# A change to a kernel

A Trainium2 kernel in raw Bass. Each change is traced through the code before it is run; then its result is given, and at the end why.

## The inputs

From the reference program:

~~~python
D_MODEL = 1024
BATCH = 1
SEQ = 256
DEPTH = 2
N_A_LAYERS = DEPTH // 2
N_B_LAYERS = DEPTH - N_A_LAYERS
CONV_WIDTH = 3
D_FF = 2816
N_HEADS = 8
QK_NOPE_DIM = 128
QK_ROPE_DIM = 64
V_HEAD_DIM = 128
Q_LORA_RANK = 512
KV_LORA_RANK = 256
ROPE_THETA = 10000.0
RMS_EPS = 1e-6
Q_BLOCK = 128
DEPTH_2 = 1
GRID_W = 64
CTX_LEN = 256
N_MIXERS = 3
EPS = 1e-6
D_FF_2 = 4 * D_MODEL
N_DIRS = 2
GLA_HEADS = 4
GLA_DK = D_MODEL // 2
GLA_DV = D_MODEL
GLA_HK = GLA_DK // GLA_HEADS
GLA_HV = GLA_DV // GLA_HEADS
GLA_IN = 2 * GLA_DK + 2 * GLA_DV
GLA_GATE_RANK = 16
GLA_TAU = 16.0
GLA_CHUNK = 64
MLSTM_HEADS = 4
MLSTM_INNER = 2 * D_MODEL
MLSTM_HD = MLSTM_INNER // MLSTM_HEADS
MLSTM_QKV_BLOCK = 4
MLSTM_N_BLOCKS = MLSTM_INNER // MLSTM_QKV_BLOCK
MLSTM_CONV = 4
MLSTM_CHUNK = 64
POOL_WINDOWS = (2, 4, 8, 16)
POOL_GROUP = D_MODEL // len(POOL_WINDOWS)
_drawn_inputs = setup_inputs
def setup_inputs(seed=0):
    out = dict(first_inputs(seed))
    for name, value in second_inputs(seed + 1).items():
        if name != "x":
            out[name + "_2"] = value
    return out
def setup_inputs(seed=0):
    import zlib
    import numpy as np
    out = dict(_drawn_inputs(seed))
    spreads = {}
    factors = {'b_mix_norm': 8.0,
     'b_q_norm': 8.0,
     'kv_in_norm': 8.0,
     'kv_norm': 8.0,
     'ffn_norm': 3.268,
     'final_norm': 2.715,
     'ada_b_2': 3.254,
     'norm1_g_2': 6.989,
     'norm2_g_2': 19.681,
     'gla_b_a_2': 6.241,
     'gla_g_head_2': 8.0,
     'final_g_2': 7.732}
    for name, (base, spread) in spreads.items():
        noise = np.random.default_rng([zlib.crc32(name.encode()), seed]).standard_normal(out[name].shape)
        drawn = base * np.exp(spread * noise) if base else spread * noise
        out[name] = jnp.asarray(drawn.astype(out[name].dtype))
    for name, factor in factors.items():
        out[name] = (out[name] * factor).astype(out[name].dtype)
    return out
~~~

## The kernel

This version passes the check below. Parts that the changes do not touch are left out, as marked.

~~~python
from contextlib import ExitStack, contextmanager
import numpy as np
import concourse.bass as bass
from concourse import mybir
F32 = mybir.dt.float32
F32R = mybir.dt.float32r
ALU = mybir.AluOpType
ACT = mybir.ActivationFunctionType
AX = mybir.AxisListType
P = 128
T = 256
D = 1024
DC = D // P
FF = 2816
FC = FF // P
HEADS = 8
HP = HEADS // 2
RQ = 512 // P
RK = 256 // P
GH = 4
CH = 64
MC = 4096 // P
# ... lines 23 to 26 left out
RING = 4
LEAD = 3
BLK = 8
PHASES = [("mix_in", 3 * DC), ("mix_out", DC), ("up0", 2 * FC), ("down0", 3 * DC), ("dkv", 4), ("dq", 4),
          ("ukv", 4), ("uq", 8), ("attn_out", DC), ("up1", 2 * FC), ("down1", 3 * DC),
# ... lines 32 to 37 stand in the diff
                  ("b_gate", 8), ("b_ada", 48), ("c", 8), ("c_ctx", 8), ("conv_mix", 3 * DC),
                  ("conv0", 3 * 2 * FC), ("conv1", 3 * 2 * FC)]:
    VEC[_name] = sum(n for _, n in VEC.values()), _n
NVEC = sum(n for _, n in VEC.values())
CST = {}
for _name, _n in [("ones", P), ("ident", P), ("mask_f", 3 * P), ("mask_b", 3 * P)]:
    CST[_name] = sum(n for _, n in CST.values()), _n
NCST = sum(n for _, n in CST.values())
ROT = {}
for _name, _n in [("mask_s", 3 * P), ("cos_q", T), ("sin_q", T), ("cos_a", T), ("sin_a", T), ("cos_b", T), ("sin_b", T)]:
    ROT[_name] = sum(n for _, n in ROT.values()), _n
NROT = sum(n for _, n in ROT.values())
class Counts:
    def __init__(self, eng):
        self.eng, self.n, self.i, self.per, self.start = eng, {}, None, {}, {}
    def value(self, sem, extra=0):
        n = self.n.get(sem.name, 0) + extra
        if self.i is None or not self.per.get(sem.name):
            return n
        return self.i * self.per[sem.name] + n
    def slot_value(self, u):
        n = u // RING + 1
# ... lines 60 to 62 left out
    def take(self, sem, by=1):
        self.n[sem.name] = self.n.get(sem.name, 0) + by
        self.eng.wait_ge(sem, self.value(sem))
    def sig(self, ins, sem, by=1):
        self.n[sem.name] = self.n.get(sem.name, 0) + by
        ins.then_inc(sem, by)
# ... lines 69 to 72 left out
    def loop(self, times, per):
        with self.eng.Fori(0, times) as i:
            self.i, self.start = i, dict(self.n)
            self.per = {s if s == "unit" else s.name: k for s, k in per.items()}
            yield i
        for name in {*self.n, *self.per}:
            k = self.n.get(name, 0) - self.start.get(name, 0)
            assert k == self.per.get(name, 0), (name, k, self.per.get(name, 0))
            self.n[name] = self.start.get(name, 0) + k * times
        self.i, self.per = None, {}
def at(t, k):
    return t[:, k * T:(k + 1) * T] if isinstance(k, int) else t[:, bass.ds(k * T, T)]
def program(nc, stream, xT, ctxT, vec, cst, rot, wa1, wa2, ada, out):
    ctx = ExitStack()
    def sb(name, cols, dt=F32, stack=ctx, rows=P):
        return stack.enter_context(nc.sbuf_tensor(name, [rows, cols], dt))
    with ctx:
        raw = sb("raw", RING * D)
        whi = sb("whi", RING * D, F32R)
        wlo = sb("wlo", RING * D, F32R)
        h = sb("h", DC * T)
        vt = sb("vt", NVEC)
# ... lines 95 to 97 left out
        rstd = sb("rstd", T)
        root = sb("root", T)
        ssum = sb("ssum", 2 * T)
        sq = sb("sq", 2 * T)
        mod = sb("mod", 64)
        gmod = sb("gmod", 3 * DC)
# ... lines 104 to 116 left out
        yhi = sb("yhi", FC * T, F32R, stage)
        ylo = sb("ylo", FC * T, F32R, stage)
# ... lines 119 to 125 left out
        ohi = sb("ohi", HEADS * T, F32R, stage)
        olo = sb("olo", HEADS * T, F32R, stage)
# ... lines 128 to 146 left out
        sm = sb("sm", 3 * 3 * P, F32, stage)
        mx = sb("mx", 3 * 8, F32, stage)
# ... lines 149 to 157 left out
        zhi = sb("zhi", DC * T, F32R, stage)
        zlo = sb("zlo", DC * T, F32R, stage)
# ... lines 160 to 178 left out
        mhi = sb("mhi", MC * T, F32R, stage)
        mlo = sb("mlo", MC * T, F32R, stage)
# ... lines 181 to 183 left out
        ps = [ctx.enter_context(nc.psum_tensor(f"ps{i}", [P, 512], F32)) for i in range(8)]
        STAT = ps[4]
        named = {}
        def ev(name):
            if name not in named:
                named[name] = ctx.enter_context(nc.semaphore(name))
            return named[name]
        raw_ready = [ev(f"raw_ready{i}") for i in range(RING)]
        hi_ready = ev("hi_ready")
        lo_ready = [ev(f"lo_ready{i}") for i in range(RING)]
        pe_units = ev("pe_units")
        tile_read = ev("tile_read")
        xhi_ready = ev("xhi_ready")
        x_ready = ev("x_ready")
# ... lines 198 to 208 left out
        y_ready = ev("y_ready")
        a_ready = ev("a_ready")
        seq_dve = ev("seq_dve")
        def col(name, k=0):
            return vt[:, VEC[name][0] + k:VEC[name][0] + k + 1]
# ... lines 214 to 222 left out
        def _(sp):
            def load_group(first, done):
                for j in range(RING):
                    if done is not None:
                        sp.wait_ge(lo_ready[j], done)
                    sp.dma_start(raw[:, j * D:(j + 1) * D], stream[first + j]).then_inc(raw_ready[j], 16)
            sp.dma_start(h[:, :], xT).then_inc(ev("x_loaded"), 16)
            sp.dma_start(vt[:, :], vec).then_inc(ev("tables"), 16)
# ... lines 231 to 235 left out
            with sp.Fori(0, UNITS // RING - 1) as g:
                load_group(g * RING + RING, g + 1)
# ... lines 238 to 242 left out
        def _(pool):
            c = Counts(pool)
            added = ev("ada_added")
            def weighted(b, scalar, acc):
                dst = ada_acc[:, acc * D:(acc + 1) * D]
                pool.wait_ge(ev("sc_ready"), 1)
                c.sig(pool.tensor_tensor(ada_p[:, :], ada_w[:, b * D:(b + 1) * D], scalar.to_broadcast([P, D]),
                                         ALU.mult), added)
# ... lines 251 to 261 stand in the diff
                for b in range(2):
                    pool.dma_start(ada_w[:, b * D:(b + 1) * D], ada[s * DC + b]).then_inc(ev(f"ada_ready{b}"), 16)
# ... lines 264 to 273 left out
                with c.loop(DC // 2 - 1, {added: 4 * len(accs), ev("ada_ready0"): 16, ev("ada_ready1"): 16}) as i:
# ... lines 275 to 279 left out
            def times(t, factor):
                return pool.tensor_tensor(t, t, factor, ALU.mult)
            for d in range(2):
# ... lines 283 to 287 left out
                first, second = (gk, gq) if d == 0 else (gq, gk)
                times(by_head(qk[d])[:, :, 0:P], by_head(first)[:, :, 0:P])
                times(by_head(qk[d])[:, :, P:T], by_head(second)[:, :, P:T])
                pool.wait_ge(ev("factors"), n + 3)
                times(kw[d][:, :].rearrange("p (m c t) -> p m c t", m=GH, c=2),
                      gk[:, :].rearrange("p (m c t) -> p m c t", m=GH, c=4)[:, :, d::2, :])
                pool.wait_ge(ev("factors"), n + 4)
                times(qf[d][:, :], gq[:, :]).then_inc(ev("decayed"), 1)
        @block.tensor
        def _(pe):
# ... lines 298 to 300 left out
            def tile_free(n, lag):
                if c.i is not None:
                    pe.wait_ge(tile_read, c.i * tiles_per[0] + (n - lag + 1))
                elif n - lag + 1 > 0:
                    pe.wait_ge(tile_read, n - lag + 1)
            def slot_of_next_unit():
                u = c.n.get("unit", 0)
# ... lines 308 to 314 stand in the diff
                    for b in range(sizes[j % len(sizes)]):
                        t, k = tile[0] + blk // K, blk % K
                        if k == 0:
                            tile_free(t, lag)
                        dst = ps[t % lag][:, 0:T]
# ... lines 320 to 325 stand in the diff
                        blk += 1
                    c.sig(last, pe_units)
# ... lines 328 to 340 stand in the diff
                        w = slice(slot * D + half * 512, slot * D + (half + 1) * 512)
                        for tk in range(2):
                            t = tile[0] + 2 * pair + tk
                            dst = ps[t % RING][:, :]
                            tok = slice(k * T + tk * P, k * T + (tk + 1) * P)
                            if first:
                                tile_free(t, RING)
                            pe.matmul(dst, hi[:, tok], whi[:, w], start=first, stop=False)
# ... lines 349 to 356 stand in the diff
            roots_besides = [0]
            def stat_of(pieces, width=T):
                c.n["root_ready"] = c.n.get("stat_ready", 0) + roots_besides[0]
                c.again(root_ready)
                for k, piece in enumerate(pieces):
                    last = pe.matmul(STAT[:, 0:width], ones, piece, start=(k == 0), stop=(k == len(pieces) - 1))
# ... lines 363 to 366 left out
            def ada_sums(s, acc, at_col):
                pe.wait_ge(ev("ada_piece"), s + 1)
                for m in range(DC):
                    last = pe.matmul(ps[7][:, at_col * DC + m:at_col * DC + m + 1],
                                     ada_acc[:, acc * D + m * P:acc * D + (m + 1) * P], ones[:, 0:1],
                                     start=True, stop=True)
                last.then_inc(ev("ada_summed"), 1)
            pe.wait_ge(ev("tables"), 32)
            units(3 * DC, DC, xhi, xlo, chunks=x_ready, then=stat, after=1)
            units(DC, DC, yhi, ylo, chunks=y_ready)
            units(4, DC, xhi, xlo, chunks=x_ready, then=stat)
# ... lines 378 to 385 stand in the diff
            ada_sums(1, 1, 7)
            pe.wait_ge(ev("kv_squares"), 1)
# ... lines 388 to 391 left out
            units(2, RK, khi, klo)
            moving([[(k, n, k == 0, k == RK - 1) for n in range(2)] for k in range(RK)], khi, klo)
            pe.wait_ge(ev("q_latent"), 1)
            units(8, RQ, chi, clo)
            def scores(hd):
# ... lines 397 to 399 left out
                for q in range(2):
                    o = ps[hd % 2][:, q * P:q * P + (q + 1) * P]
                    keys = (q + 1) * P
                    pe.matmul(o, qn[:, hd * T + q * P:hd * T + (q + 1) * P], kn[:, hd * T:hd * T + keys],
                              start=True, stop=False)
                    last = pe.matmul(o, qr[:, hd // 2 * T + q * P:hd // 2 * T + (q + 1) * P],
                                     kr[:, hd % 2 * T:hd % 2 * T + keys], start=False, stop=True)
                last.then_inc(ev("scores"), 1)
            def turn(hd):
                pe.wait_ge(ev("weights"), hd + 1)
                if hd >= 2:
                    pe.wait_ge(ev("turned_read"), hd - 1)
                for s in range(3):
                    o = hd % 3 * 3 * P + s * P
                    last = pe.transpose(ps[2 + hd % 2][:, s * P:(s + 1) * P], sm[:, o:o + P], ident)
                last.then_inc(ev("turned"), 1)
            x_before = c.n["x_ready"]
            def values(hd):
                pe.wait_ge(ev("turned_read"), hd + 1)
                if hd >= 2:
                    pe.wait_ge(x_ready, x_before + hd - 1)
                o, p0 = ps[5 + hd % 2], hd % 2 * 3 * P
# ... lines 422 to 427 stand in the diff
            for hd in range(HEADS + 1):
                if hd < HEADS:
                    turn(hd)
                    if hd + 2 < HEADS:
# ... lines 432 to 446 stand in the diff
                                     start=(k == 0), stop=(k == DC - 1))
                last.then_inc(ev("gate_in"), 1)
            def gate_out(n, d):
                i = 2 * n + d
                pe.wait_ge(ev("gate_in_read"), n + 1)
                if i:
                    pe.wait_ge(ev("gate_read"), i)
                for m in range(GH):
                    last = pe.matmul(ps[5 + m // 2][:, m % 2 * T:(m % 2 + 1) * T],
                                     wa2s[:, (d * GH + m) * P:(d * GH + m + 1) * P], t1[:, :], start=True, stop=True)
                last.then_inc(ev("gate_out"), 1)
# ... lines 458 to 461 left out
            units(8, DC, xhi, xlo, chunks=x_ready)
            gate_in(0)
            gate_out(0, 0)
            moving(V_PARTS, xhi, xlo)
            stat()
            units(8, DC, xhi, xlo)
# ... lines 468 to 475 stand in the diff
                hd, d = n // 2, n % 2
                dst = ps[n % 4]
# ... lines 478 to 480 left out
                for b in range(2):
# ... lines 482 to 484 left out
                    keys = kw[d][:, (hd * 2 + b) * CH:(hd * 2 + b + 1) * CH]
                    if d == 0:
                        pe.matmul(dst[0:CH, c0 + CH:c0 + P], keys, qd[d][:, o + b * P + CH:o + (b + 1) * P],
                                  start=True, stop=True)
                    else:
                        pe.matmul(dst[CH:P, c0:c0 + CH], keys, qd[d][:, o + b * P:o + b * P + CH],
# ... lines 491 to 511 left out
            for d in range(2):
                pe.wait_ge(ev("ctx_decayed"), d + 1)
                pe.wait_ge(ev("gla_masked"), 4)
                for tk in range(2):
                    if 2 * d + tk:
                        pe.wait_ge(ev("ctx_turned_read"), 2 * d + tk)
                    for m in range(GH):
                        o = (d * GH + m) * T + tk * P
                        last = pe.transpose(ps[7][:, m * P:(m + 1) * P], a32[:, o:o + P], ident)
                    last.then_inc(ev("ctx_turned"), 1)
                pe.wait_ge(ev("ctx_turned_read"), 2 * d + 2)
                for m in range(GH):
                    dst = ps[2 * d + m // 2][:, m % 2 * T:(m % 2 + 1) * T]
# ... lines 525 to 537 left out
                    gla_scores(2 * hd + 5)
            units(DC, DC, zhi, zlo, chunks=y_ready)
# ... lines 540 to 547 stand in the diff
            c = Counts(act)
            def settled():
                act.wait_ge(ev("tables"), 32)
            def hi(n=1):
                for _ in range(n):
                    u = c.n.get("hi_ready", 0)
                    if u >= UNITS:
                        return
                    s = u % RING
                    landed = 16 * (u // RING + 1)
                    if c.i is not None:
                        landed = c.i * (4 * c.per["hi_ready"]) + landed
                    act.wait_ge(raw_ready[s], landed)
                    if u >= RING:
                        act.wait_ge(pe_units, c.value(hi_ready, 1 - RING))
                    c.sig(act.activation(whi[:, s * D:(s + 1) * D], raw[:, s * D:(s + 1) * D], ACT.Copy), hi_ready)
            def square(src, k, slot, scale=1.0):
                if c.n.get("sq_ready", 0) >= 2:
                    added = c.value(sq_ready, -1)
                    if c.i is not None:
# ... lines 568 to 622 left out
            act.activation(sc[:, :], vt[:, VEC["c"][0]:VEC["c"][0] + 16], ACT.Silu).then_inc(ev("sc_ready"), 1)
# ... lines 624 to 654 left out
            for u in range(4):
                hi()
                for k in range(2 * u, 2 * u + 2):
                    c.sig(act.activation(at(ohi, k), at(h, k), ACT.Copy, scale=col("g_mix1", k)), xhi_ready)
            c.take(tile_read, 2)
            act.activation(ksq[:, :], kf[:, :], ACT.Square).then_inc(ev("kv_squares"), 1)
            hi(4)
# ... lines 662 to 666 left out
            act.activation(khi[:, :], kf[:, :], ACT.Copy).then_inc(ev("khi_ready"), 1)
            hi(2)
            act.wait_ge(ev("q_normed"), 1)
            act.activation(chi[:, :], cf[:, :], ACT.Copy).then_inc(ev("chi_ready"), 1)
            hi(10)
            c.n["tile_read"] += 8 + 4 + 16
            for hd in range(HEADS + 3):
                if hd < HEADS:
                    act.wait_ge(ev("negmax"), hd + 1)
                    m0 = hd % 3 * 8
                    for q in range(2):
                        s0 = hd % 3 * 3 * P + q * P
                        s = sm[:, s0:s0 + (q + 1) * P]
                        last = act.activation(s, s, ACT.Exp, bias=mx[:, m0 + 2 + q:m0 + 3 + q],
                                              accum_out=mx[:, m0 + 4 + q:m0 + 5 + q])
                    last.then_inc(ev("exps"), 1)
                if 1 <= hd <= HEADS:
                    g = hd - 1
                    act.wait_ge(ev("turned"), g + 1)
                    if g >= 2:
                        act.wait_ge(ev("head_out"), g - 1)
                    act.activation(pt[:, g % 2 * 3 * P:(g % 2 + 1) * 3 * P], ps[2 + g % 2][:, 0:3 * P], ACT.Copy)\
                        .then_inc(ev("turned_read"), 1)
                if hd >= 3:
                    g = hd - 3
                    act.wait_ge(ev("head_out"), g + 1)
                    c.sig(act.activation(at(ohi, g), ps[5 + g % 2][:, 0:T], ACT.Copy), xhi_ready)
            resid(1, "g_ffn1")
            sqrt_stat(D)
            ffn_up("conv1")
            resid(3, None, "g_fin1")
            def modulated(dst, beside=False):
                for k in range(DC):
                    if beside and k % 2:
                        hi()
                    c.take(a_ready)
                    c.sig(act.activation(at(dst, k), at(a32, k), ACT.Copy), xhi_ready)
            def log_gate(i):
                if i in (1, 2):
                    act.wait_ge(ev("factors"), 4 * i)
                act.wait_ge(ev("gate_out"), i + 1)
                for m in range(GH):
                    last = act.activation(at(za, m), ps[5 + m // 2][:, m % 2 * T:(m % 2 + 1) * T], ACT.Abs,
                                          bias=col("b_gate", i % 2 * GH + m))
# ... lines 711 to 717 left out
            def decays(d, part):
                s = INV_TAU if d == 0 else -INV_TAU
                act.wait_ge(ev("expo"), 4 * d + part + 1)
# ... lines 721 to 732 left out
            act.wait_ge(ev("var_ready"), 1)
            c.sig(act.activation(root[:, :], at(sq, 0), ACT.Sqrt, scale=1.0 / D, bias=EPS), root_ready)
            modulated(xhi)
            hi(8)
# ... lines 737 to 739 left out
            hi(2)
            log_gate(0)
            hi(2)
            act.wait_ge(ev("ctx_loaded"), 16)
            for k in range(DC):
                if k % 2 == 0:
                    hi()
                square(a32, k, k)
            hi()
            sqrt_stat(D)
            modulated(zhi, True)
            c.n["tile_read"] += 4
            for m in range(4, DC):
                if m >= 5:
                    hi()
                decays(0, m - 4)
            hi(2)
# ... lines 757 to 763 stand in the diff
            def ctx_factors(d):
                act.wait_ge(ev("expo"), 9 + d)
# ... lines 766 to 771 stand in the diff
            hi(3)
            c.take(tile_read, 16)
            act.activation(rsil[:, :], rsil[:, :], ACT.Silu).then_inc(ev("rsil_ready"), 1)
            for hd in range(GH):
                act.wait_ge(ev("gla_out"), hd + 1)
                act.activation(osq[:, :], ps[5 + hd % 3][:, :], ACT.Square).then_inc(ev("gla_squares"), 1)
                sqrt_stat(2 * P)
                for vc in range(2):
                    c.take(y_f32)
                    c.sig(act.activation(at(zhi, 2 * hd + vc), at(rsil, 2 * hd + vc), ACT.Copy), yhi_ready)
# ... lines 782 to 784 left out
            c.n["pe_units"] = UNITS - 2 * MC
            with c.loop(MC // 4, {hi_ready: 4, pe_units: 4, tile_read: 4, y_f32: 4, yhi_ready: 4}) as i:
                def inner_hi(j):
                    settled()
                    c.take(y_f32)
                    c.sig(act.activation(at(mhi, i * 4 + j), at(ms, j), ACT.Copy), yhi_ready)
                for j in range(4):
                    hi()
# ... lines 793 to 807 left out
        def _(dve):
            c = Counts(dve)
            tile = [0]
            def lo(n=1):
                for _ in range(n):
                    u = c.n.get("unit", 0)
                    if u >= UNITS:
                        return
                    w = slice(u % RING * D, (u % RING + 1) * D)
                    c.take(hi_ready)
                    dve.tensor_tensor(wlo[:, w], raw[:, w], whi[:, w], ALU.subtract).then_inc(lo_ready[u % RING], 1)
                    c.n["unit"] = u + 1
            def link(ins):
                c.sig(ins, seq_dve)
                c.again(seq_dve)
# ... lines 823 to 835 left out
            def reciprocal_root(dst):
                c.take(root_ready)
                c.sig(dve.reciprocal(dst[:, :], root[:, :]), rstd_ready)
                c.again(rstd_ready)
# ... lines 840 to 850 left out
            def ffn_up(conv):
                base = VEC[conv][0]
# ... lines 853 to 856 left out
                def product_lo(k, f):
                    c.take(yhi_ready)
                    c.sig(dve.tensor_tensor(at(ylo, k), at(prod, f), at(yhi, k), ALU.subtract), y_ready)
                def steps(i, first):
                    for j in range(4):
                        older = not (first and j == 0)
# ... lines 863 to 865 left out
                        c.sig(dve.tensor_tensor(U[:, j * (T + 2) + 2:(j + 1) * (T + 2)], result(1), rstd[:, :],
                                                ALU.mult), tile_read)
                        if older:
                            c.again(seq_dve)
                            c.sig(tap_zero((j - 1) % 4, vt_col(w)), conv_ready)
                            if j % 2 == 0:
# ... lines 872 to 878 stand in the diff
                                          seq_dve: 4}) as i:
                    steps(i + 1, False)
                w = base + 3 * (2 * FC - 1)
# ... lines 882 to 885 left out
                product_lo(FC - 1, 1)
            def resid(units_per, gain, gate=None, gained=False):
                clear_sum()
                n = 4 * units_per
                squares = 8 if gained else 4
                per = {hi_ready: n, "unit": n, pe_units: n, tile_read: 4, sq_ready: squares, ssum_ready: squares}
                if gain:
                    per |= {xhi_ready: 4, x_ready: 4}
                with c.loop(2, per) as i:
                    def finish(m):
                        if gain:
                            split_lo(i * 4 + m, vt_col(i * 4 + (VEC[gain][0] + m)))
                            add_square(m)
                        elif gained:
                            add_square(0)
                            add_square(1, 1)
# ... lines 902 to 908 stand in the diff
                        else:
                            ins = dve.scalar_tensor_tensor(out=hm, in0=r, scalar=mod[:, bass.ds(i * 4 + (gate + m), 1)],
                                                           in1=hm, op0=ALU.mult, op1=ALU.add)
# ... lines 912 to 917 stand in the diff
            dve.wait_ge(ev("tables"), 32)
            dve.wait_ge(ev("x_loaded"), 16)
            for k in range(DC):
                split_lo(k, col("g_mix0", k))
                if k == 3:
                    lo()
            lo(2)
            for k in range(DC):
                add_square(k)
            reciprocal_root(rstd)
            dve.wait_ge(ev("pads"), 1)
            with c.loop(2, {hi_ready: 12, "unit": 12, pe_units: 12, tile_read: 12, u_ready: 4, tap_ready: 4,
                            y_f32: 4, yhi_ready: 4, y_ready: 4, seq_dve: 8}) as i:
                def split_lo_of(j):
                    c.take(yhi_ready)
                    c.sig(dve.tensor_tensor(at(ylo, i * 4 + j), at(prod, j % 2), at(yhi, i * 4 + j), ALU.subtract),
                          y_ready)
                for j in range(4):
                    c.sig(dve.tensor_tensor(at(sil, 0), result(1), rstd[:, :], ALU.mult), tile_read)
                    lo()
# ... lines 938 to 958 left out
            for u in range(4):
                lo()
                for k in range(2 * u, 2 * u + 2):
                    c.take(xhi_ready)
                    c.sig(dve.scalar_tensor_tensor(out=at(olo, k), in0=at(h, k), scalar=col("g_mix1", k),
                                                   in1=at(ohi, k), op0=ALU.mult, op1=ALU.subtract), x_ready)
                dst = at(kf, u) if u < RK else at(rt, u - RK)
                c.sig(dve.tensor_tensor(dst, result(1), rstd[:, :], ALU.mult), tile_read)
            dve.wait_ge(ev("tables_late"), 48)
            c.again(tile_read)
            for half, names in enumerate((("cos_a", "sin_a"), ("cos_b", "sin_b"))):
                dve.tensor_tensor(at(rt, 2), at(rt, 0), rot_of(names[0]), ALU.mult)
                link(dve.tensor_tensor(at(rt, 3), at(rt, 1), rot_of(names[1]), ALU.mult))
                link(dve.tensor_tensor(at(kr, half), at(rt, 2), at(rt, 3), ALU.add))
            for j in range(RQ):
                lo()
                c.sig(dve.tensor_tensor(at(cf, j), result(1), rstd[:, :], ALU.mult), tile_read)
            reciprocal_root(rk)
            for k in range(RK):
                last = dve.scalar_tensor_tensor(out=at(kf, k), in0=at(kf, k), scalar=col("g_kv", k), in1=rk[:, :],
                                                op0=ALU.mult, op1=ALU.mult)
# ... lines 980 to 994 stand in the diff
            for n in range(2):
                for tk in range(2):
                    c.sig(dve.tensor_copy(vv[:, tk * D + n * 512:tk * D + (n + 1) * 512],
                                          result(2 if n + tk == 0 else 0, 512)), tile_read)
            for u in range(4):
                lo()
                for m in range(2):
                    c.sig(dve.tensor_scalar(at(qn, 2 * u + m), result(m == 0), QK_SCALE, None, ALU.mult), tile_read)
            for u in range(4):
                lo()
# ... lines 1005 to 1007 left out
                dve.tensor_tensor(at(rt, 2), at(rt, 0), rot_of("cos_q"), ALU.mult)
                link(dve.tensor_tensor(at(rt, 3), at(rt, 1), rot_of("sin_q"), ALU.mult))
# ... lines 1010 to 1015 stand in the diff
                    if hd >= 3:
                        dve.wait_ge(ev("turned"), hd - 2)
                    dve.tensor_tensor(sm[:, s0:s0 + 3 * P], ps[hd % 2][:, 0:3 * P], rot_of("mask_s"), ALU.add)\
                        .then_inc(ev("masked"), 1)
                    dve.wait_ge(ev("masked"), hd + 1)
                    dve.tensor_reduce(mx[:, m0:m0 + 1], sm[:, s0:s0 + P], AX.X, ALU.max)
# ... lines 1022 to 1039 stand in the diff
            link(dve.memset(pads, 0.0))
            ffn_up("conv1")
            resid(3, None, gained=True)
            def modulated(src, g0, s0, lo_dst, beside=False):
                for k in range(DC + 2):
                    if k < DC:
                        c.sig(dve.scalar_tensor_tensor(out=at(a32, k), in0=at(src, k), scalar=gmod[:, g0 + k:g0 + k + 1],
                                                       in1=rstd[:, :], op0=ALU.mult, op1=ALU.mult), seq_dve)
                    if 1 <= k <= DC:
                        c.again(seq_dve, 1 if k < DC else 0)
                        c.sig(dve.tensor_scalar(at(a32, k - 1), at(a32, k - 1), mod[:, s0 + k - 1:s0 + k], None, ALU.add),
                              a_ready)
                    if k >= 2:
                        c.take(xhi_ready)
                        c.sig(dve.tensor_tensor(at(lo_dst, k - 2), at(a32, k - 2), at(xhi if lo_dst is xlo else zhi, k - 2),
                                                ALU.subtract), x_ready)
                    if beside and k % 2 == 0 and k >= 2:
                        if k >= 4:
                            c.sig(dve.tensor_copy(at(rsil, k // 2 - 2), result(1)), tile_read)
                        lo()
# ... lines 1060 to 1081 left out
            def chunks(t, n):
                return t.rearrange("p (m c t) -> p m c t", m=GH, c=n)
            def decays(d, part):
                sums = by_head(pb, T + 1)[:, :, 1 - d:T + 1 - d]
                by_chunk = sums.rearrange("p m (c t) -> p m c t", t=CH)
                if part == 0:
                    ins = dve.tensor_tensor(chunks(za[:, :], 4), by_chunk, border(CH * d, CH, 4, CH), ALU.subtract)
                elif part == 1:
                    ins = dve.tensor_tensor(by_head(zm), sums, one_border(P), ALU.subtract)
                elif part == 2:
                    dve.wait_ge(ev("factors"), 4 * d + 1)
                    ins = dve.tensor_tensor(chunks(za[:, 0:GH * 2 * CH], 2), by_chunk[:, :, d::2, :],
                                            border(CH, P, 2, CH), ALU.subtract)
                else:
                    dve.wait_ge(ev("factors"), 4 * d + 2)
                    ins = (dve.tensor_copy(by_head(zm), sums) if d == 0 else
                           dve.tensor_tensor(by_head(zm), sums, one_border(T), ALU.subtract))
                ins.then_inc(ev("expo"), 1)
            dve.wait_ge(ev("ada_summed"), 8)
            b_ada = VEC["b_ada"][0]
            dve.tensor_tensor(mod[:, 0:48], ps[7][:, 0:48], vt[:, b_ada:b_ada + 48], ALU.add)
            link(dve.tensor_tensor(mod[:, 48:64], ps[7][:, 48:64], vt[:, b_ada:b_ada + 16], ALU.add))
# ... lines 1104 to 1126 stand in the diff
            lo(2)
            log_decay(0)
            lo(2)
            for k in range(DC):
                if k % 2 == 0:
                    lo()
# ... lines 1133 to 1137 left out
            lo()
            reciprocal_root(rstd)
            modulated(a32, 2 * DC, 6 * DC, zlo, True)
            for m in range(3, DC):
                c.sig(dve.tensor_copy(at(rsil, m), result(1)), tile_read)
                if m >= 5:
                    lo()
                if m >= 4:
                    decays(0, m - 4)
            for m in range(GH):
                c.sig(dve.tensor_copy(at(ck, m), result(1)), tile_read)
                lo()
                if m == 1:
                    log_decay(1)
            dve.wait_ge(ev("gate_in"), 2)
# ... lines 1153 to 1159 stand in the diff
                log_decay(2 + d)
                sums = by_head(pb, T + 1)[:, :, 1 - d:T + 1 - d]
                dve.tensor_tensor(by_head(za), sums, one_border(T if d == 0 else 0),
                                  ALU.subtract).then_inc(ev("expo"), 1)
            def ctx_keys(d):
                w = slice(d * GH * T, (d + 1) * GH * T)
                dve.wait_ge(ev("factors"), 9 + d)
                dve.tensor_tensor(a32[:, w], a32[:, w], ck[:, :], ALU.mult).then_inc(ev("ctx_decayed"), 1)
            def ctx_state(d):
                w = slice(d * GH * T, (d + 1) * GH * T)
                for tk in range(2):
# ... lines 1171 to 1173 left out
                    dve.tensor_copy(kt[:, tk * GH * P:(tk + 1) * GH * P], ps[7][:, :]).then_inc(ev("ctx_turned_read"), 1)
                dve.wait_ge(ev("state_out"), d + 1)
# ... lines 1176 to 1186 stand in the diff
                if n >= 4:
                    dve.wait_ge(ev("gla_out"), n // 2 - 1)
                dve.tensor_tensor(att[:, n % 4 * 3 * P:(n % 4 + 1) * 3 * P], ps[n % 4][:, 0:3 * P],
                                  cst_of("mask_b" if n % 2 else "mask_f"), ALU.mult).then_inc(ev("gla_masked"), 1)
# ... lines 1191 to 1199 stand in the diff
                    gla_mask(2 * hd + 5)
                reciprocal_root(rstd)
                for vc in range(2):
                    k = 2 * hd + vc
                    tmp = at(zm, vc)
                    ins = dve.scalar_tensor_tensor(out=tmp, in0=ps[5 + hd % 3][:, vc * T:(vc + 1) * T],
                                                   scalar=col("g_head", k), in1=rstd[:, :], op0=ALU.mult, op1=ALU.mult)
                    if vc == 1:
                        ins.then_inc(ev("gla_read"), 1)
                        dve.wait_ge(ev("gla_read"), hd + 1)
                    else:
                        link(ins)
                    dve.wait_ge(ev("rsil_ready"), 1)
                    c.sig(dve.tensor_tensor(at(rsil, k), at(rsil, k), tmp, ALU.mult), y_f32)
                for vc in range(2):
                    k = 2 * hd + vc
                    c.take(yhi_ready)
                    c.sig(dve.tensor_tensor(at(zlo, k), at(rsil, k), at(zhi, k), ALU.subtract), y_ready)
            resid(1, None, gate=2 * DC)
            reciprocal_root(rstd)
            modulated(h, DC, 3 * DC, xlo)
            with c.loop(MC // 4, {hi_ready: 4, "unit": 4, tile_read: 4, y_f32: 4, yhi_ready: 4,
                                  y_ready: 4}) as i:
# ... lines 1223 to 1244 left out
            with c.loop(DC // 2 - 1, {hi_ready: 8, "unit": 8, pe_units: 8, tile_read: 2, sq_ready: 2,
                                      ssum_ready: 2}) as i:
# ... lines 1247 to 1256 left out
def tiles(w, order=None, pad=0):
    K, M = w.shape[0] // P, w.shape[1] // P
# ... lines 1259 to 1264 left out
def wide(w):
    K, M = w.shape[0] // P, w.shape[1] // 512
    return w.reshape(K, P, M, 4, P).transpose(2, 0, 3, 1, 4).reshape(-1, P, P)
def lay_out(a):
# ... lines 1269 to 1281 left out
    parts = [
# ... lines 1283 to 1335 left out
~~~

## The check

Each version is built for the chip and then run in the instruction-level simulator with its race detector on. The run must end, and the outputs must be finite and agree with the reference within bounds. A version can fail by a data race, a semaphore race, a deadlock, NaN or inf, wrong values, a read of memory that it has not written, or a refusal by the build. The simulator fills memory that was never written with NaN and refuses most reads of bytes that still belong to an earlier tile.

## Change 1, to the kernel above

~~~diff
--- before.py
+++ after.py
@@ -32,6 +32,8 @@
           ("gla_q", 4), ("gla_k", 4), ("gla_v", 8), ("gla_r", 8), ("ctx_k", 4), ("ctx_v", 8),
           ("gla_out", DC), ("mlp_up", MC), ("mlp_down", MC)]
 UNITS = sum(n for _, n in PHASES)
+PHASE_AT = {name: sum(n for _, n in PHASES[:i]) for i, (name, _) in enumerate(PHASES)}
+assert PHASE_AT["up0"] % RING == 0 and PHASE_AT["up1"] % RING == 0 and LEAD == RING - 1
 VEC = {}
 for _name, _n in [("g_mix0", 8), ("g_ffn0", 8), ("g_kvin", 8), ("g_mix1", 8), ("g_q", 4), ("g_kv", 2),
                   ("g_ffn1", 8), ("g_fin1", 8), ("g_n1", 8), ("g_n2", 8), ("g_fin2", 8), ("g_head", 8),
@@ -251,11 +253,22 @@
                 c.again(added)
                 c.sig(pool.tensor_tensor(dst, dst, ada_p[:, :], ALU.add), added)
                 c.again(added)
+            def split_beside_vector(first):
+                slot = slice((RING - 1) * D, RING * D)
+                c.n["hi_ready"] = first
+                with c.loop(FC // 2, {hi_ready: RING}):
+                    c.take(hi_ready, RING)
+                    pool.tensor_tensor(wlo[:, slot], raw[:, slot], whi[:, slot], ALU.subtract)\
+                        .then_inc(lo_ready[RING - 1], 1)
             pool.wait_ge(ev("sc_ready"), 1)
             for s in range(6):
+                if s == 1:
+                    split_beside_vector(PHASE_AT["up0"])
+                if s == 5:
+                    split_beside_vector(PHASE_AT["up1"])
                 accs = (0, 1) if s < 2 else (s % 2,)
-                if s in (1, 2, 4):
-                    pool.wait_ge(ev("ada_summed"), {1: 2, 2: 4, 4: 6}[s])
+                if s in (1, 2, 4, 5):
+                    pool.wait_ge(ev("ada_summed"), {1: 2, 2: 4, 4: 5, 5: 6}[s])
                 for acc in accs:
                     c.sig(pool.memset(ada_acc[:, acc * D:(acc + 1) * D], 0.0), added)
                 c.again(added)
@@ -308,7 +321,7 @@
                 pe.wait_ge(lo_ready[u % RING], c.slot_value(u))
                 c.n["unit"] = u + 1
                 return u % RING
-            def units(n, K, hi, lo, sizes=(BLK,), lag=RING, chunks=None, then=None, after=0):
+            def units(n, K, hi, lo, sizes=(BLK,), lag=RING, chunks=None, then=None, after=0, final=None):
                 blk = 0
                 for j in range(n):
                     slot = slot_of_next_unit()
@@ -320,6 +333,8 @@
                         w = slice(slot * D + b * P, slot * D + (b + 1) * P)
                         if chunks is not None and j == 0:
                             c.take(chunks)
+                        if final is not None and k == K - 1:
+                            pe.wait_ge(y_ready, final)
                         pe.matmul(dst, whi[:, w], at(hi, k), start=(k == 0), stop=False)
                         pe.matmul(dst, whi[:, w], at(lo, k), start=False, stop=False)
                         last = pe.matmul(dst, wlo[:, w], at(hi, k), start=False, stop=(k == K - 1))
@@ -328,13 +343,13 @@
                     if then is not None and j == after:
                         then()
                 tile[0] += blk // K
-            def looped(times, n, K, hi, lo, sizes=(BLK,), lag=RING):
+            def looped(times, n, K, hi, lo, sizes=(BLK,), lag=RING, final=None):
                 t = tile[0]
                 tiles_per[0] = sum(sizes[j % len(sizes)] for j in range(n)) // K
                 with c.loop(times, {"unit": n, pe_units: n}):
-                    units(n, K, hi, lo, sizes, lag)
+                    units(n, K, hi, lo, sizes, lag, final=final)
                 tile[0] = t + times * tiles_per[0]
-            def moving(parts, hi, lo, then=None):
+            def moving(parts, hi, lo, between={}):
                 for j, unit in enumerate(parts):
                     slot = slot_of_next_unit()
                     for half, (k, pair, first, final) in enumerate(unit):
@@ -349,8 +364,8 @@
                             pe.matmul(dst, lo[:, tok], whi[:, w], start=False, stop=False)
                             last = pe.matmul(dst, hi[:, tok], wlo[:, w], start=False, stop=final)
                     c.sig(last, pe_units)
-                    if then is not None and j == 2:
-                        then()
+                    if j in between:
+                        between[j]()
                 tile[0] += 4
             V_PARTS = [[(2 * j % DC + b, j // 4, 2 * j % DC + b == 0, 2 * j % DC + b == DC - 1) for b in range(2)]
                        for j in range(8)]
@@ -378,8 +393,9 @@
             looped(FC // 2 - 1, 4, DC, xhi, xlo)
             ada_sums(0, 0, 0)
             ada_sums(0, 1, 6)
-            c.take(y_ready, FC)
-            looped(2, 12, FC, yhi, ylo, (8, 8, 6))
+            c.take(y_ready, FC - 1)
+            c.n["y_ready"] += 1
+            looped(2, 12, FC, yhi, ylo, (8, 8, 6), final=c.n["y_ready"])
             units(4, DC, xhi, xlo, chunks=x_ready, then=stat)
             units(4, DC, ohi, olo, chunks=x_ready)
             ada_sums(1, 0, 1)
@@ -422,6 +438,7 @@
                 pe.matmul(o[:, 0:T], vv[:, hd * P:(hd + 1) * P], pt[:, p0:p0 + T], start=True, stop=False)
                 pe.matmul(o[:, P:T], vv[:, D + hd * P:D + (hd + 1) * P], pt[:, p0 + T:p0 + 3 * P], start=False, stop=True)\
                     .then_inc(ev("head_out"), 1)
+            ada_sums(2, 0, 2)
             pe.wait_ge(tile_read, tile[0])
             scores(0)
             scores(1)
@@ -432,15 +449,15 @@
                         scores(hd + 2)
                 if hd >= 1:
                     values(hd - 1)
-            ada_sums(2, 0, 2)
             units(DC, DC, ohi, olo, chunks=x_ready)
             ada_sums(3, 1, 3)
             units(4, DC, xhi, xlo, chunks=x_ready, then=stat)
             looped(FC // 2 - 1, 4, DC, xhi, xlo)
             ada_sums(4, 0, 4)
+            c.take(y_ready, FC - 1)
+            c.n["y_ready"] += 1
+            looped(2, 12, FC, yhi, ylo, (8, 8, 6), final=c.n["y_ready"])
             ada_sums(5, 1, 5)
-            c.take(y_ready, FC)
-            looped(2, 12, FC, yhi, ylo, (8, 8, 6))
             def gate_in(n):
                 for k in range(DC):
                     last = pe.matmul(ps[7][0:32, 0:T], wa1s[:, k * 32:(k + 1) * 32], at(a32, k),
@@ -468,8 +485,7 @@
             gate_out(0, 1)
             units(4, DC, zhi, zlo, chunks=x_ready)
             gate_in(1)
-            moving(V_PARTS, zhi, zlo, lambda: gate_out(1, 0))
-            gate_out(1, 1)
+            moving(V_PARTS, zhi, zlo, {2: lambda: gate_out(1, 0), 6: lambda: gate_out(1, 1)})
             pe.wait_ge(tile_read, tile[0])
             pe.wait_ge(ev("decayed"), 2)
             def gla_scores(n):
@@ -540,8 +556,9 @@
             stat()
             units(4, DC, xhi, xlo, chunks=x_ready)
             looped(MC // 4 - 1, 4, DC, xhi, xlo)
-            c.take(y_ready, MC)
-            looped(DC // 2, 8, MC, mhi, mlo, lag=2)
+            c.take(y_ready, MC - 1)
+            c.n["y_ready"] += 1
+            looped(DC // 2, 8, MC, mhi, mlo, lag=2, final=c.n["y_ready"])
             stat()
         @block.scalar
         def _(act):
@@ -757,7 +774,8 @@
             log_gate(1)
             hi(2)
             for part in range(4):
-                hi()
+                if part != 1:
+                    hi()
                 decays(1, part)
             hi()
             log_gate(2)
@@ -766,6 +784,7 @@
                 act.activation(a32[:, d * GH * T:(d + 1) * GH * T], za[:, :], ACT.Exp,
                                scale=-INV_TAU if d == 0 else INV_TAU).then_inc(ev("factors"), 1)
             ctx_factors(0)
+            hi()
             act.wait_ge(ev("factors"), 9)
             log_gate(3)
             ctx_factors(1)
@@ -872,7 +891,11 @@
                                 product(1 - j // 2)
                             elif j > 1 or not first:
                                 product_lo(i * 2 + (j // 2 - 1), 1 - j // 2)
-                        lo()
+                        if j:
+                            lo()
+                        else:
+                            c.n["hi_ready"] += 1
+                            c.n["unit"] += 1
                 steps(0, True)
                 with c.loop(FC // 2 - 1, {hi_ready: 4, "unit": 4, pe_units: 4, tile_read: 4, tap_ready: 4,
                                           conv_ready: 4, sil_ready: 2, y_f32: 2, yhi_ready: 2, y_ready: 2,
@@ -902,7 +925,8 @@
                         else:
                             add_square(m)
                     for m in range(4):
-                        lo(units_per)
+                        if units_per > 1:
+                            lo(units_per)
                         r, hm = result(units_per), at(h, i * 4 + m)
                         if gate is None:
                             ins = dve.tensor_tensor(hm, r, hm, ALU.add)
@@ -912,6 +936,8 @@
                         c.sig(ins, tile_read)
                         if m:
                             finish(m - 1)
+                        if units_per == 1:
+                            lo()
                     finish(3)
             dve.memset(U[:, :], 0.0).then_inc(ev("pads"), 1)
             clear_sum()
@@ -980,15 +1006,17 @@
             last.then_inc(ev("kv_normed"), 1)
             dve.wait_ge(ev("khi_ready"), 1)
             dve.tensor_tensor(klo[:, :], kf[:, :], khi[:, :], ALU.subtract).then_inc(ev("kv_latent"), 1)
-            for u in range(2):
-                lo()
+            def keys(u):
                 for m in range(4):
                     c.sig(dve.tensor_copy(at(kn, 4 * u + m), result(m == 0)), tile_read)
+                lo()
+            keys(0)
             reciprocal_root(rq)
             for k in range(RQ):
                 last = dve.scalar_tensor_tensor(out=at(cf, k), in0=at(cf, k), scalar=col("g_q", k), in1=rq[:, :],
                                                 op0=ALU.mult, op1=ALU.mult)
             last.then_inc(ev("q_normed"), 1)
+            keys(1)
             dve.wait_ge(ev("chi_ready"), 1)
             dve.tensor_tensor(clo[:, :], cf[:, :], chi[:, :], ALU.subtract).then_inc(ev("q_latent"), 1)
             lo(2)
@@ -1010,6 +1038,18 @@
                 dve.tensor_tensor(at(qr, u), at(rt, 2), at(rt, 3), ALU.add).then_inc(ev("queries"), 1)
                 dve.wait_ge(ev("queries"), u + 1)
             for hd in range(HEADS + 3):
+                if hd >= 3:
+                    g = hd - 3
+                    c.take(xhi_ready)
+                    c.sig(dve.tensor_tensor(at(olo, g), ps[5 + g % 2][:, 0:T], at(ohi, g), ALU.subtract), x_ready)
+                if 1 <= hd <= HEADS:
+                    g = hd - 1
+                    s0, m0 = g % 3 * 3 * P, g % 3 * 8
+                    dve.wait_ge(ev("exps"), g + 1)
+                    link(dve.reciprocal(mx[:, m0 + 6:m0 + 8], mx[:, m0 + 4:m0 + 6]))
+                    dve.tensor_scalar(sm[:, s0:s0 + P], sm[:, s0:s0 + P], mx[:, m0 + 6:m0 + 7], None, ALU.mult)
+                    dve.tensor_scalar(sm[:, s0 + P:s0 + 3 * P], sm[:, s0 + P:s0 + 3 * P], mx[:, m0 + 7:m0 + 8], None,
+                                      ALU.mult).then_inc(ev("weights"), 1)
                 if hd < HEADS:
                     s0, m0 = hd % 3 * 3 * P, hd % 3 * 8
                     dve.wait_ge(ev("scores"), hd + 1)
@@ -1022,18 +1062,6 @@
                     link(dve.tensor_reduce(mx[:, m0 + 1:m0 + 2], sm[:, s0 + P:s0 + 3 * P], AX.X, ALU.max))
                     dve.tensor_scalar(mx[:, m0 + 2:m0 + 4], mx[:, m0:m0 + 2], -1.0, None, ALU.mult)\
                         .then_inc(ev("negmax"), 1)
-                if 1 <= hd <= HEADS:
-                    g = hd - 1
-                    s0, m0 = g % 3 * 3 * P, g % 3 * 8
-                    dve.wait_ge(ev("exps"), g + 1)
-                    link(dve.reciprocal(mx[:, m0 + 6:m0 + 8], mx[:, m0 + 4:m0 + 6]))
-                    dve.tensor_scalar(sm[:, s0:s0 + P], sm[:, s0:s0 + P], mx[:, m0 + 6:m0 + 7], None, ALU.mult)
-                    dve.tensor_scalar(sm[:, s0 + P:s0 + 3 * P], sm[:, s0 + P:s0 + 3 * P], mx[:, m0 + 7:m0 + 8], None,
-                                      ALU.mult).then_inc(ev("weights"), 1)
-                if hd >= 3:
-                    g = hd - 3
-                    c.take(xhi_ready)
-                    c.sig(dve.tensor_tensor(at(olo, g), ps[5 + g % 2][:, 0:T], at(ohi, g), ALU.subtract), x_ready)
             resid(1, "g_ffn1")
             reciprocal_root(rstd)
             pads = U[:, :].rearrange("p (j t) -> p j t", t=T + 2)[:, :, 0:2]
@@ -1104,23 +1132,30 @@
             for n, (scale, gain) in enumerate(((8, "g_n1"), (32, "g_n2"), (56, "g_n1"))):
                 link(dve.scalar_tensor_tensor(out=gmod[:, n * DC:(n + 1) * DC], in0=mod[:, scale:scale + DC], scalar=1.0,
                                               in1=vt[:, VEC[gain][0]:VEC[gain][0] + DC], op0=ALU.add, op1=ALU.mult))
+            g = VEC["g_fin1"][0]
+            link(dve.tensor_tensor(gmod[:, 0:DC], gmod[:, 0:DC], vt[:, g:g + DC], ALU.mult))
+            first_rstd = sq[:, T:2 * T]
+            reciprocal_root(first_rstd)
+            link(dve.tensor_tensor(at(sq, 0), STAT[:, T:2 * T], first_rstd, ALU.mult))
+            dve.tensor_tensor(at(sq, 0), at(sq, 0), first_rstd, ALU.mult).then_inc(ev("var_ready"), 1)
             reciprocal_root(rstd)
-            link(dve.tensor_tensor(at(sq, 0), STAT[:, T:2 * T], rstd[:, :], ALU.mult))
-            dve.tensor_tensor(at(sq, 0), at(sq, 0), rstd[:, :], ALU.mult).then_inc(ev("var_ready"), 1)
-            for k in range(DC):
-                ins = dve.scalar_tensor_tensor(out=at(h, k), in0=at(h, k), scalar=col("g_fin1", k), in1=rstd[:, :],
-                                               op0=ALU.mult, op1=ALU.mult)
-            link(ins)
-            reciprocal_root(rstd)
+            link(dve.tensor_tensor(rstd[:, :], rstd[:, :], first_rstd, ALU.mult))
             modulated(h, 0, 0, xlo)
             dve.memset(one_t[:, :], 1.0)
             link(dve.memset(pb[:, :], 0.0))
+            def final_norm(k):
+                ins = dve.scalar_tensor_tensor(out=at(h, k), in0=at(h, k), scalar=col("g_fin1", k), in1=first_rstd,
+                                               op0=ALU.mult, op1=ALU.mult)
+                if k == DC - 1:
+                    link(ins)
             for m in range(GH):
                 lo()
                 c.sig(dve.tensor_scalar(at(gq, m), result(1), GLA_SCALE, None, ALU.mult), tile_read)
+                final_norm(m)
             for m in range(GH):
                 lo()
                 c.sig(dve.tensor_copy(at(gk, m), result(1)), tile_read)
+                final_norm(GH + m)
             dve.wait_ge(ev("gate_in"), 1)
             dve.tensor_copy(t1[:, :], ps[7][0:32, 0:T]).then_inc(ev("gate_in_read"), 1)
             clear_sum()
@@ -1153,7 +1188,8 @@
             dve.wait_ge(ev("gate_out"), 2)
             dve.tensor_copy(t1[:, :], ps[7][0:32, 0:T]).then_inc(ev("gate_in_read"), 1)
             for part in range(4):
-                lo()
+                if part != 1:
+                    lo()
                 decays(1, part)
             lo()
             def ctx_exponents(d):
@@ -1176,11 +1212,12 @@
                 dve.tensor_copy(state[:, w.start:w.start + 512], ps[2 * d][:, :])
                 dve.tensor_copy(state[:, w.start + 512:w.stop], ps[2 * d + 1][:, :]).then_inc(ev("state_read"), 1)
             ctx_exponents(0)
+            lo()
+            ctx_keys(0)
             for n in range(2):
                 for tk in range(2):
                     c.sig(dve.tensor_copy(cval[:, tk * D + n * 512:tk * D + (n + 1) * 512],
                                           result(8 if n + tk == 0 else 0, 512)), tile_read)
-            ctx_keys(0)
             ctx_exponents(1)
             def gla_mask(n):
                 dve.wait_ge(ev("gla_scores"), n + 1)
@@ -1191,9 +1228,9 @@
             for n in range(4):
                 gla_mask(n)
             ctx_keys(1)
-            lo(3)
             ctx_state(0)
             ctx_state(1)
+            lo(3)
             for hd in range(GH):
                 if hd + 2 < GH:
                     gla_mask(2 * hd + 4)
~~~

### Trace

1. The hunks in diff order.
 - `PHASE_AT` and an assert: constants only.
 - Pool: `split_beside_vector` writes `wlo` slot 3, waits `hi_ready` and increments `lo_ready[3]`. It runs at s == 1 and s == 5, and the `ada_summed` thresholds change.
 - PE `units`/`looped`: `final` wait on `y_ready` at k == K-1. `moving`: `between` dictionary.
 - PE down0, down1 and mlp_down: `take` of one chunk fewer, then `final`.
 - PE: `ada_sums(2, 0, 2)` earlier, `ada_sums(5, 1, 5)` later, both on ps[7]. `gate_out(1, 1)` moves to j == 6 (ps[5], ps[6]).
 - Act: one `hi()` moves from part 1 to after `ctx_factors(0)`.
 - DVE `ffn_up`: no `lo` at j == 0. `resid`: `lo` later when `units_per` is 1.
 - DVE: `keys(u)` around the rq normalisation.
 - DVE attention loop: blocks `hd >= 3` and `1 <= hd <= HEADS` move ahead of the mask block.
 - DVE final norm: `first_rstd` in sq[:, T:2T], and scaling of h beside gq/gk.
 - DVE: one `lo` shifted, `ctx_keys(0)` before the `cval` copies, `lo(3)` after `ctx_state`.

2. Phase constants. up0 starts at 24 + 8 = 32. up1 starts at 32 + 44 + 24 + 4 + 4 + 4 + 8 + 8 = 128. Both are multiples of 4 and LEAD is 3, so the assert holds.

3. Does Pool take exactly the units DVE skips? DVE has split 3 + 24 + 8 = 35 units on reaching up0, so j == 0 skips unit 35, slot 3, then 39, up to 75. Pool trip i waits `hi_ready` at 32 + 4 + 4i: 36 at first, 56 at i = 5, 76 at i = 10. Trip i therefore covers unit 35 + 4i. Before up1 the DVE count is 35 + 44 + 24 + 4 + 4 + 2 + 2 + 8 + 8 = 131, again slot 3. The skipped step adds 1 to `hi_ready` and to `unit`, so the loop sums of 4 hold.

4. Can the increments of `lo_ready[3]` from DVE and Pool change places? Unit 31 is DVE's (value 8), unit 35 Pool's (value 9). Pool needs `hi_ready` 36, and Act gives that only after `act.wait_ge(pe_units, c.value(hi_ready, 1 - RING))` = 32, which PE reaches after waiting for value 8. The same chain frees `wlo` slot 3. On the way back, DVE's unit 79 needs `pe_units` 76, which follows Pool's unit 75. Ordered. Pool reads only SBUF here, which is legal for it.

5. Does Pool's place in the s loop block PE? s = 0 is complete before the first split, so `ada_sums(0, ...)` after up0 finds its piece. At s = 4 the threshold 5 covers `ada_sums(2, 0, 2)`, the last reader of acc 0. At s = 5 the threshold 6 covers `ada_sums(3, 1, 3)`, and `ada_sums(5, 1, 5)` stands after up1, whose last unit on PE waits for Pool's last split, so PE does not ask for a piece that Pool still holds behind the split. No cycle.

6. `final`: PE takes 21 of 22 chunks and then `pe.wait_ge(y_ready, final)` guards each k == 21. DVE issues `product_lo(FC - 1, 1)` before `resid`, so the wait is met without any down unit. It is only weaker than the old full wait. For mlp_down, lag 2: tile t goes to ps[t % 2], while unread tile t-1 has the other parity. Closed.

7. `resid` with `units_per == 1`: at m, units up to m + 2 are already split, so PE never needs the later `lo` for `result(1)`. `keys`: before them units up to 110 are split; keys(0) reads unit 108, keys(1) reads 109. `q_normed` now comes earlier, and Act waits for it only after `hi(2)`, which needs unit 108. The code that produces q's root is left out, but it stands ahead of `khi` on Act. No fault is shown.

8. The attention loop on DVE at iteration hd is now: olo of hd-3, weights of hd-1, then mask and `negmax` of hd. The question is whether Act supplies `xhi_ready` for hd-3 before it needs `negmax` of hd. Act's loop is printed in full and the diff does not touch it. Its order at hd is:
 - `act.wait_ge(ev("negmax"), hd + 1)` and the Exp pair, `exps`;
 - `act.wait_ge(ev("turned"), g + 1)` for g = hd-1, and the copy with `turned_read`;
 - for hd >= 3, g = hd-3: `act.wait_ge(ev("head_out"), g + 1)` and the `ohi` copy with `xhi_ready`.

9. By hand.
 - hd = 0: DVE masks head 0 and raises `negmax` to 1; Act raises `exps` to 1.
 - hd = 1: DVE waits `exps` 1, raises `weights` to 1, then `negmax` to 2. Act raises `exps` to 2, then waits `turned` 1, which PE gives after `weights` 1.
 - hd = 2: DVE waits `exps` 2, raises `weights` to 2 and `negmax` to 3. Act raises `exps` to 3 and handles `turned` 2.
 - hd = 3: DVE first executes `c.take(xhi_ready)` for g = 0. Act produces that increment in its own iteration 3, g = 0, behind `act.wait_ge(ev("negmax"), 4)`. `negmax` 4 is raised only by DVE's mask block of iteration 3, which now stands behind the `take`.
 Each waits for the other.

10. Could a surplus in `xhi_ready` let the `take` through? The eight `ohi` signals of the dkv phase are matched by eight takes in DVE's dkv loop. Earlier pairs are partly in lines left out, but each take must mean its own chunk for the subtraction to read a finished `ohi`. Could another engine raise `negmax`? Its only increment is the DVE `tensor_scalar` with -1.0. Could Act pass its wait out of order? The Trainium skill's PSUM page describes the ScalarE and VectorE queues as strict FIFO. In the old order DVE raised `negmax` 4 before taking `xhi_ready`, so the cycle is new.

11. Does PE break it? PE supplies `head_out` and `turned`, neither of which raises `negmax` or `xhi_ready`. After `turn(2)`, `turn(3)` waits `weights` 4, which also lies behind the blocked DVE. No escape.

12. Remaining places. `gate_out(1, 1)` at j == 6 follows unit 230. DVE splits 230 before `ctx_exponents(0)`, and Act's hi of 230 needs only `pe_units` 227, so `log_gate(2)` is reachable; `gate_read` is raised in lines left out. Act and DVE both have unit 231 after the first context factors. `ctx_keys(0)` waits `factors` 9, which follows DVE's own `expo` 9, later than the `ck` copies. `lo(3)` covers units 232 to 234, which PE wants only after `ctx_state`. `first_rstd` lies in the half of `sq` beside `at(sq, 0)`, and the folded gain makes gmod carry g_fin1, so h may be scaled later. No fault is shown.

13. Weighing. The Pool split is the boldest change, and the `pe_units` chain orders it. The attention reorder puts `take(xhi_ready)` for head 0 ahead of the `negmax` that Act needs before it can signal it. This holds on every schedule and is met before the end of the attention. The forecast is a deadlock at hd = 3, with DVE on `xhi_ready` and Act on `negmax` 4.

Verdict before the run: it deadlocks (chance of passing: 3 in 100).

### Result

The version deadlocked.

~~~text
DeadlockException: Deadlock detected!
simulate(): machine quiescent with 14 timeline(s) still parked — deadlock:
  Core 0: ACT waits for DVE, DVE waits for ACT.
  The program has branches, so an instruction said to be still to come may never run.
  Core 0: ACT is stuck at I-5993 (Activation, kernel.py:697): negmax (Sem169) is 3 and must be >= 4. DVE I-8121 (TensorScalarPtr, kernel.py:1063) would add 1, but comes 8 instructions after I-8108, where DVE is stuck; 4 more instructions would add to it.
  Core 0: DVE is stuck at I-8108 (TensorTensor, kernel.py:1044): xhi_ready (Sem111) is 32 and must be >= 33. ACT I-5999 (Activation, kernel.py:710) would add 1, but comes 4 instructions after I-599
~~~

## Trying a fix

Step 9 found it: Act waits for negmax 4 and has 3; DVE waits in the `olo` block for xhi_ready 33 and has 32. The repair can put head hd's `negmax` ahead of that take; the weights block may stay early. The message is cut at the end.

~~~diff
--- before.py
+++ after.py
@@ -1039,8 +1039,4 @@
                 dve.wait_ge(ev("queries"), u + 1)
             for hd in range(HEADS + 3):
-                if hd >= 3:
-                    g = hd - 3
-                    c.take(xhi_ready)
-                    c.sig(dve.tensor_tensor(at(olo, g), ps[5 + g % 2][:, 0:T], at(ohi, g), ALU.subtract), x_ready)
                 if 1 <= hd <= HEADS:
                     g = hd - 1
@@ -1063,4 +1059,8 @@
                     dve.tensor_scalar(mx[:, m0 + 2:m0 + 4], mx[:, m0:m0 + 2], -1.0, None, ALU.mult)\
                         .then_inc(ev("negmax"), 1)
+                if hd >= 3:
+                    g = hd - 3
+                    c.take(xhi_ready)
+                    c.sig(dve.tensor_tensor(at(olo, g), ps[5 + g % 2][:, 0:T], at(ohi, g), ALU.subtract), x_ready)
             resid(1, "g_ffn1")
             reciprocal_root(rstd)
~~~

At hd = 3 DVE waits for `exps` 3, which needs only `negmax` 3, then raises `weights` 3 and `negmax` 4, so Act can reach its `ohi` copy before DVE takes `xhi_ready`. No count changes. `values(2)` needs only head 0's `x_ready`, after `scores(5)` is issued. The risk left is a fault behind the attention, in the second Pool split, the folded final norm or the context moves; their printed orders look closed. Chance of passing: 88 in 100.

The patched version passed the check.

The run confirms that the circular wait is gone and that the rest of change 1 passes with it; it was not run on a chip, and no hunk was tested alone. The patch cures the fault, giving up only the early `olo` block. Two phrases are false: "needs only `negmax` 3", since Act first passes `turned` 1, and "needs only head 0's `x_ready`", since `values(2)` also waits for `turned_read` 3.

## Why change 1 failed

The rule comes from the code: each engine stops at a wait in its own order, and two engines never proceed when each is stuck at a wait that only a signal behind the other's wait can meet. Before the change DVE finished the mask work of an iteration before it asked for Act's last result of that iteration, which matched Act's own order. The Trainium skill's PSUM page calls both queues strict FIFO, so a chip should hang too (not run).

The trace in hindsight. The forecast was right, by the real cause: steps 8 and 9 decided it.

Step 11 is false in one place: "after `turn(2)`, `turn(3)` waits `weights` 4". DVE has raised `weights` only to 2 by hd = 2, and `turn(2)` waits for 3, so PE parks at `turn(2)`. Its conclusion stands, because PE raises neither `negmax` nor `xhi_ready`, and `values(0)` has already given the `head_out` 1 that Act's copy for head 0 needs.

Step 10 left earlier `xhi_ready` pairs to omitted lines; the message shows that there was no surplus. Steps 7 and 12 rested partly on omitted lines for q's root and `gate_read`; the patched version passes with those hunks unchanged.

To carry over. When blocks are reordered inside one engine's loop, write the partner engine's waits and signals for each set of conditional blocks that an iteration can run, the first with all of them included, and check that no signal now stands behind a wait that depends on it.
